# A change to a kernel

A Trainium2 kernel in raw Bass. Each change is traced through the code before it is run; then its result is given, and at the end why.

## The inputs

From the reference program:

~~~python
D_MODEL = 1024
BATCH = 1
SEQ = 512
DEPTH = 1
N_META = 16
POOL_WIDTH = D_MODEL // 2
POOL_WINDOWS = (2, 4, 8, 16)
POOL_GROUP = POOL_WIDTH // len(POOL_WINDOWS)
N_HEADS = 8
HEAD_DIM = 64
ATTN_WIDTH = N_HEADS * HEAD_DIM
Q_BLOCK = 128
RMS_EPS = 1e-6
IN_SIZES = (POOL_WIDTH, POOL_WIDTH, ATTN_WIDTH, ATTN_WIDTH, ATTN_WIDTH, ATTN_WIDTH, N_HEADS, D_MODEL, D_MODEL)
N_IN = 2 * POOL_WIDTH + 4 * ATTN_WIDTH + N_HEADS + 2 * D_MODEL
N_HEADS_2 = D_MODEL // HEAD_DIM
N_SB_HEADS = N_HEADS_2 // 2
N_CA_HEADS = N_HEADS_2 - N_SB_HEADS
D_SB = N_SB_HEADS * HEAD_DIM
D_CA = N_CA_HEADS * HEAD_DIM
D_IN = 3 * D_SB + 3 * D_CA
D_FF = 4 * D_MODEL
CHUNK = 64
LEFT_CHUNKS = 8
BAND = (LEFT_CHUNKS + 1) * CHUNK
REL_CLIP = 128
N_REL = 2 * REL_CLIP + 1
EPS = 1e-6
NEG_INF = -1e30
_drawn_inputs = setup_inputs
def setup_inputs(seed=0):
    out = dict(first_inputs(seed))
    for name, value in second_inputs(seed + 1).items():
        if name != "x":
            out[name + "_2"] = value
    return out
def setup_inputs(seed=0):
    import zlib
    import numpy as np
    out = dict(_drawn_inputs(seed))
    spreads = {}
    factors = {'meta_tokens': 3.465,
     'norm_g': 6.23,
     'final_norm_g': 2.872,
     'g_norm1_2': 8.0,
     'g_q_2': 8.0,
     'g_k_2': 8.0,
     'rel_bias_2': 8.0,
     'g_norm2_2': 8.0,
     'b_ada_2': 3.408}
    for name, (base, spread) in spreads.items():
        noise = np.random.default_rng([zlib.crc32(name.encode()), seed]).standard_normal(out[name].shape)
        drawn = base * np.exp(spread * noise) if base else spread * noise
        out[name] = __import__('jax').numpy.asarray(drawn.astype(out[name].dtype))
    for name, factor in factors.items():
        out[name] = (out[name] * factor).astype(out[name].dtype)
    return out
~~~

## The kernel

This version passes the check below. Parts that the changes do not touch are left out, as marked.

~~~python
from contextlib import ExitStack
import concourse.bass as bass
from concourse import mybir
F32 = mybir.dt.float32
F32R = mybir.dt.float32r
ALU = mybir.AluOpType
ACT = mybir.ActivationFunctionType
AX = mybir.AxisListType
D = 1024
SEQ = 512
META = 16
TOK = META + SEQ
UNIT = 2048
NEG = -1.0e30
EPS = 1e-6
NR, NH = 3, 2
# ... lines 17 to 39 stand in the diff
    out += [("rows", "w_in_2", kh, 1024) for kh in range(2)]
    for p in range(4):
        out.append(("cols", "w_in_2", 128 * p, 512 + 128 * p))
    for ch in range(2):
        for kh in (1, 0):
            out.append(("rows", "w_o_2", kh, 512 * ch))
    for q in range(4):
        for j in range(4):
            out.append(("cols", "w1_2", 1024 * q + 256 * j, 1024 * q + 256 * j + 128))
# ... lines 49 to 55 stand in the diff
def n_score(h, i):
    return 4 * h + 4 - i
def n_turn(h, j):
    return (5 * h if h in FG else 40 + 4 * (h - 8)) + 4 - j
# ... lines 60 to 74 left out
def beats_of(pieces, per_step, ready):
    flat, first = [], []
    for g, n in enumerate(per_step):
        first.append(len(flat))
        for _ in range(n):
# ... lines 80 to 93 stand in the diff
    over = [("half", 1), ("v", 5), ("za", 2), ("za", 4)] + [("ku", m + 1) for m in range(8)]
    for e_ in range(4):
        over += [("g", 4 * e_ + 2), ("g", 4 * e_ + 4), ("up", 4 * e_ + 4)]
    over += [("half", 2), ("out", 4), ("half", 3), ("out", 8), ("half", 4), ("vca", 4)]
# ... lines 98 to 103 left out
    with ExitStack() as ctx:
        def sb(name, shape, dt=F32, where=ctx):
            return where.enter_context(nc.sbuf_tensor(name, shape, dt))
        psum = ctx.enter_context(nc.psum_tensor("psum", [128, 8, 512], F32))
        bank = [psum[:, i, :] for i in range(8)]
        raw = sb("raw", [128, NR, UNIT])
        wh = sb("wh", [128, NH, UNIT], F32R)
        wl = sb("wl", [128, NH, UNIT], F32R)
# ... lines 112 to 116 left out
        ones = sb("ones", [128, TOK])
        blk = sb("blk", [128, 128])
        eps = sb("eps", [128, 1])
        mis = sb("mis", [128, 2112])
        gt = sb("gt", [128, 2, D])
# ... lines 122 to 136 stand in the diff
        wfb = sb("wfb", [128, 8, 128], where=first)
        wfh = sb("wfh", [128, 8, 128], F32R, where=first)
        wfl = sb("wfl", [128, 8, 128], F32R, where=first)
# ... lines 140 to 142 left out
        ub, us, pw = mis[:, 0:528], (mis[:, 528:1056], mis[:, 1056:1584]), mis[:, 1584:2096]
        za = gt.rearrange("p a b -> p (a b)").rearrange("p (a b) -> p a b", a=4)
# ... lines 145 to 152 left out
        y_sb = sb("y_sb", [128, 2, SEQ], where=b1)
        b1.close()
        z_raw = [sgt[:, SEQ * i:SEQ * i + SEQ] for i in range(4)]
        y_raw = [two[:, 0, :], two[:, 1, :], y_sb[:, 0, :], y_sb[:, 1, :]]
        w1 = ExitStack()
        x1 = sb("x1", [128, 4, D], where=w1)
        gf = sb("gf", [128, D], where=w1)
# ... lines 160 to 165 stand in the diff
        sg = sgt[:, 0:2048].rearrange("p (a b) -> p a b", a=4)
        b2 = ExitStack()
        v_ca = sb("v_ca", [128, 4, 8, 128], F32R, where=b2)
# ... lines 169 to 175 left out
        bt = (sgt[:, 0:512], sgt[:, 512:1024])
        gb = (sgt[:, 1024:1537], sgt[:, 1538:2051])
        sq = two
        qs = [(q_2[:, i, :], k_2[:, i, :]) for i in range(2)] + [(mis[:, 1024:1536], mis[:, 1536:2048])]
        w2 = ExitStack()
        x2 = sb("x1b", [128, 4, D], where=w2)
        xn2 = sb("xnb", [128, 4, D], where=w2)
        w2.close()
# ... lines 184 to 200 stand in the diff
        f_qk = {p: m for m, (kind, p) in enumerate(ORDER_1) if kind == "qk"}
        beats_f, first_f = beats_of(pieces_of(FG), [0] * 16 + [1] * 112 + [1, 2] * 16,
# ... lines 203 to 214 left out
        for b_, x_ in [*enumerate(beats_f), *enumerate(beats_s)]:
# ... lines 216 to 248 left out
        def small(h, i):
            c = 320 + 4 * (n_score(h, i) % 16)
            return sm[:, c:c + 1], sm[:, c + 1:c + 2], sm[:, c + 2:c + 3]
        def n_sb(h, i):
            return n_score(h, i) - 64
# ... lines 254 to 267 stand in the diff
            return (8 * ee + 4 + i) % 3
# ... lines 269 to 273 left out
        def _(e):
            todo = [0]
            def loads_to(last):
                while todo[0] <= min(last, len(units) - 1):
# ... lines 278 to 292 stand in the diff
            e.wait_ge(v["scan"], 1)
# ... lines 294 to 301 left out
            loads_to(7)
            for m in range(10):
                for b_ in range(first_f[16 * m], first_f[16 * m + 16]):
# ... lines 305 to 317 stand in the diff
            def table(h):
                if h > 9:
                    e.wait_ge(v["score"], n_score(h - 2, 0))
                e.dma_start(bt[h % 2], rel[h - 8]).then_inc(d[f"bt{h % 2}"], 16)
# ... lines 322 to 335 stand in the diff
                e.dma_start(x2[:, i, :], kept[i]).then_inc(d[f"y{i}"], 16)
            loads_to(len(units))
# ... lines 338 to 344 stand in the diff
                        e.wait_ge(t[name], count)
                    e.wait_ge(d[f"w{n % NR}"], 16 * (n // NR + 1))
                e.activation(wh[:, w % NH, 512 * c:512 * c + 512], raw_of(n, c), ACT.Copy).then_inc(a["wh"], 1)
            def slot(w, s_):
# ... lines 349 to 363 left out
            for kt in range(8):
                e.activation(hh[:, kt, 0:META], bank[4][:, 16 * kt:16 * kt + 16], ACT.Copy,
                             scale=c_ng[:, kt:kt + 1]).then_inc(a["hm"], 1)
            e.dma_start(pw, poolw).then_inc(d["pw"], 16)
            def h_first(kt):
                e.wait_ge(t["tp0"], kt + 1)
                e.activation(hh[:, kt, META:TOK], bank[(5, 6, 4)[kt % 3]], ACT.Copy,
                             scale=c_ng[:, kt:kt + 1]).then_inc(a["hh0"], 1)
# ... lines 372 to 389 left out
            for i in range(5):
                r = 128 if i < 4 else META
                e.wait_ge(t["v"], i + 1)
                if i == 0:
                    e.wait_ge(t["tp0"], 8)
                e.activation(v2[0:r, i, :, 0:64], bank[i if i < 4 else 7][0:r, :].rearrange("p (h c) -> p h c", h=8),
                             ACT.Copy).then_inc(a["v"], 1)
                if i in (0, 2):
# ... lines 398 to 404 stand in the diff
            e.activation(fe[:, :], fe[:, :], ACT.Exp, scale=-1.0).then_inc(a["f"], 1)
# ... lines 406 to 422 left out
            def sigmoids(h, i):
                n = 128 * (i + 1)
                gg = gb[n_score(h, i) % 2]
# ... lines 426 to 429 left out
                    e.wait_ge(v["pw"], n_sb(h, i) - 2)
# ... lines 431 to 433 left out
            def turned(h, j):
                _, ph, _, _, _ = head(h)
# ... lines 436 to 481 left out
            for n in range(steps_f):
# ... lines 483 to 492 left out
                if w < W_G and k == 7:
                    kind, p = ORDER_1[n // 16]
# ... lines 495 to 504 left out
                elif w < W_G and k == 15:
                    kind, p = ORDER_1[n // 16]
# ... lines 507 to 510 left out
                    else:
                        if p:
                            e.wait_ge(v["u"], p * (p + 3) // 2)
                        e.activation(ub.rearrange("p (a b) -> p a b", a=2), psum[:, 1:3, 0:264],
                                     ACT.Copy).then_inc(a["u"], 1)
                elif k % 8 == 7:
                    i = (n - 128) // 8
                    e.wait_ge(t["g"], i + 1)
                    e.wait_ge(v["yz"], i + 1)
# ... lines 520 to 537 stand in the diff
                    if ee == 0:
# ... lines 539 to 545 stand in the diff
                            e.wait_ge(v["m"], 6 * (ee - 1) + 3 * dd + s_ // 4 + 1)
                            e.activation(sg[:, i % 4, :], bank[g_bank(ee, 2 * dd + s_ // 4)],
                                         ACT.Sigmoid).then_inc(a["g"], 1)
# ... lines 549 to 555 stand in the diff
                        if n == 0:
                            e.wait_ge(t["value"], n_turn(7, -1))
                            e.wait_ge(v["turn"], n_turn(7, -1))
                        e.activation(mh[:, n, :], two[:, 0, :], ACT.Copy).then_inc(a["mh"], 1)
# ... lines 560 to 607 left out
            def inverse(p, sub):
                e.wait_ge(t["ss"], 2 * p + sub + 1)
                e.activation(sq[:, sub, :], bank[2], ACT.Ln, scale=1.0 / 64, bias=eps[:, :]).then_inc(a["ln"], 1)
            for n in range(steps_s):
# ... lines 612 to 618 stand in the diff
                    if k == 4:
                        inverse(n // 16 - 1, 1)
                        e.wait_ge(a["ln"], 2 * (n // 16))
                        e.activation(sq[:, :, :], sq[:, :, :], ACT.Exp, scale=-0.5).then_inc(a["sq_s"], 1)
# ... lines 623 to 637 left out
                elif 96 <= n < 160 and k % 8 == 7:
# ... lines 639 to 642 left out
                    e.activation(qs[(4 + p) % 3][sub], bank[sub], ACT.Copy,
                                 scale=(0.125, 1.0)[sub]).then_inc(a["q"], 1)
# ... lines 645 to 672 left out
            for q in range(4):
# ... lines 674 to 687 left out
                for m in range(4):
                    w = W_MLP + 8 * q + 4 + m
                    for s_ in range(8):
                        slot(w, s_)
                        if q == 3 and m % 2 and s_ % 2:
                            ch, i = m // 2, s_ // 2
                            e.wait_ge(v["x3"], 2 * (24 + 4 * ch + i) + 2)
                            e.dma_start(out[128 * i:128 * i + 128, 512 * ch:512 * ch + 512],
                                        x2[:, i, 512 * ch:512 * ch + 512]).then_inc(d["out"], 16)
            e.wait_ge(d["out"], 16 * 8)
# ... lines 698 to 722 stand in the diff
                src = xm[:, :] if i == 0 else xt[:, i - 1, :]
                e.wait_ge(g["rs0"], 2 * i + 2)
                e.tensor_scalar(src, src, sm[0:src.shape[0], 310 + i:311 + i], None, ALU.mult).then_inc(v["xn0"], 1)
            e.wait_ge(a["hm"], 8)
# ... lines 727 to 750 left out
            e.tensor_tensor(wfl[:, :, :], wfb[:, :, :], wfh[:, :, :].bitcast(F32), ALU.subtract).then_inc(v["wfl"], 1)
            for i in range(5):
# ... lines 753 to 757 left out
                if i in (1, 3):
# ... lines 759 to 766 stand in the diff
            e.wait_ge(a["f"], 3)
# ... lines 768 to 771 left out
            e.tensor_tensor_scan(fc[:, :], ones[:, :], fa[:, :], 0.0, ALU.mult, ALU.add).then_inc(v["scan"], 1)
# ... lines 773 to 778 left out
                        e.tensor_tensor(za[:, n, :], bank[n % 2], za[:, n, :], ALU.mult).then_inc(v["za"], 1)
# ... lines 780 to 783 left out
            def logits(h, i):
                n = 128 * (i + 1)
                mx, _, _ = small(h, i)
# ... lines 787 to 820 left out
                e.wait_ge(g["mask1"], 2 * n_sb(h, i))
# ... lines 822 to 900 left out
                    e.tensor_tensor(y_raw[p], y_raw[p], z_raw[p], ALU.mult).then_inc(v["yz"], 1)
                else:
                    e.wait_ge(a["yh"], p + 1)
                    e.tensor_tensor(al[:, p, :], y_raw[p], ah[:, p, :].bitcast(F32), ALU.subtract).then_inc(v["yl"], 1)
            for n in range(steps_f):
# ... lines 906 to 916 left out
                for p in range(4):
                    if n == (130, 133, 136, 140)[p]:
                        pool_gate(p, 0)
                    if n == (132, 135, 138, 142)[p]:
# ... lines 921 to 940 stand in the diff
                e.wait_ge(a["g"], 4 * ee + i + 1)
                if i % 2 == 0:
                    if n:
                        e.wait_ge(a["mh"], n)
# ... lines 945 to 953 left out
                e.tensor_tensor(ml[:, n, :], two[:, 0, :], mh[:, n, :].bitcast(F32), ALU.subtract).then_inc(v["ml"], 1)
            for ee in range(4):
                for dd in range(2):
                    w = W_G + 3 * ee + dd
                    if ee == 0:
# ... lines 959 to 969 stand in the diff
                        merge_lower(2 * ee + s_ // 4)
            def residual_1(ch, i):
                o = x1[:, i, 512 * ch:512 * ch + 512]
# ... lines 973 to 975 left out
                e.tensor_tensor(o, bank[OUT_BANK[ch][i]], o, ALU.add).then_inc(v["x1"], 1)
# ... lines 977 to 988 left out
                    e.tensor_scalar(xn[:, i, :], xi, sm[:, 388 + i:389 + i], None, ALU.mult).then_inc(v["xn1"], 1)
            for w in range(W_OUT, W_VCA):
                for k in range(16):
# ... lines 992 to 995 left out
                    if w == W_VCA - 1 and k in (10, 14):
                        norm_1(k // 4 - 2, 0)
            norm_1(2, 0)
# ... lines 999 to 1030 stand in the diff
                    i = k // 4
                    e.wait_ge(a["vca"], i + 1)
                    e.tensor_tensor(v_ca[:, i, :, 64:128], bank[(4, 5, 7, 6)[i]].rearrange("p (h c) -> p h c", h=8),
                                    v_ca[:, i, :, 0:64].bitcast(F32), ALU.subtract).then_inc(v["vca"], 1)
            for n in range(steps_s):
# ... lines 1036 to 1042 stand in the diff
                    for sub in range(2):
                        e.wait_ge(v["q"], 2 * p + sub + 1)
                        e.tensor_tensor(qs[p % 3][sub], qs[p % 3][sub], sq[:, sub, :], ALU.mult).then_inc(v["qn"], 1)
                for b_ in range(first_s[n], first_s[n + 1]):
                    beat(beats_s, b_)
                if n < 64 and k % 8 == 7:
                    p, sub = n // 16, k // 8
                    e.wait_ge(a["sq"], 2 * p + sub + 1)
# ... lines 1051 to 1057 stand in the diff
                                    ALU.mult).then_inc(v["q"], 1)
                elif 80 <= n < 96 and k % 4 == 3:
                    i = k // 4
                    e.wait_ge(a["vsb"], i + 1)
# ... lines 1062 to 1065 left out
            def add_gated(j, bk, ready, n, ch, i, sem):
                o = x2[:, i, 512 * ch:512 * ch + 512]
# ... lines 1068 to 1077 stand in the diff
                    e.wait_ge(d[f"y{i}"], 32)
                e.tensor_tensor(dst, bank[bk], gt[:, j, 512 * ch:512 * ch + 512], ALU.mult).then_inc(sem, 1)
                e.wait_ge(sem, 2 * n + 1)
                e.tensor_tensor(o, o, dst, ALU.add).then_inc(sem, 1)
# ... lines 1082 to 1085 left out
            for w in range(W_O + 1, W_MLP):
                for k in range(16):
                    if k % 2:
                        slot(w, k // 2)
                    if w != W_O + 2 and k % 4 == 3:
                        ch = (w - W_O) // 2
                        add_gated(0, k // 4 + 4 * ch, t["o"], 4 * ch + k // 4, ch, k // 4, v["x2"])
                    if w == W_MLP - 1 and k in (10, 14):
                        norm_2(k // 4 - 2)
# ... lines 1095 to 1101 stand in the diff
                    e.wait_ge(v["sl"], n - 1)
                else:
# ... lines 1104 to 1110 left out
            for q in range(4):
                for j in range(4):
# ... lines 1113 to 1119 stand in the diff
                            square_lo(8 * q + 2 * j)
                    if w == W_MLP:
# ... lines 1122 to 1133 left out
        def _(e):
# ... lines 1135 to 1160 left out
            def mask_sb(h, i):
                p, gg = block_p(h, i), gb[n_score(h, i) % 2]
                n = p.shape[1]
                e.wait_ge(a["sig"], n_sb(h, i))
                e.affine_select(out=p[:, n - 128:n], in_=p[:, n - 128:n], compare_op=ALU.is_gt, fill=0.0, base=0,
                                pattern=[[-1, 128]], channel_multiplier=1).then_inc(g["mask1"], 1)
# ... lines 1167 to 1182 stand in the diff
                rstd(a["n2"], i, 388 + i, 128, g["rs2"])
            e.wait_ge(v["m"], 24)
            for i in range(2):
                e.memset(gb[i][:, 512:513], 1.0).then_inc(g["gb"], 1)
# ... lines 1187 to 1195 left out
        def _(e):
# ... lines 1197 to 1304 left out
            def turn(h, j):
# ... lines 1306 to 1309 left out
                    e.wait_ge(v["pw"], n_sb(h, i0))
                else:
                    e.wait_ge(a["norm"], n_score(h, i0))
                if prev:
                    e.wait_ge(v["turn"], prev)
                elif bk == 3:
                    e.wait_ge(v["v"], 4)
# ... lines 1317 to 1323 stand in the diff
                                      ident[:, :])
                ins.then_inc(t["turn"], 1)
            def value(h, j):
                _, ph, pl, vals, _ = head(h)
                i0, rows, w_ = max(j, 0), (128 if j >= 0 else META), 512 - 128 * max(j, 0)
# ... lines 1329 to 1339 left out
                e.matmul(bank[7][:, 128 * i0:512], lhs, ph[0:rows, PT[j]:PT[j] + w_], start=(j == 3), stop=False,
                         skip_group_check=True)
                e.matmul(bank[7][:, 128 * i0:512], lhs, pl[0:rows, PT[j]:PT[j] + w_], start=False,
                         stop=(j == LAST_J[h]), skip_group_check=True).then_inc(t["value"], 1)
            def beat(x_):
                if x_ is None:
                    return
                kind, h, i = x_
# ... lines 1348 to 1393 left out
            for i in range(4):
                w = W_G + i // 2
                for k in range(8):
# ... lines 1397 to 1411 left out
                    for b_ in range(first_f[n], first_f[n + 1]):
# ... lines 1413 to 1441 stand in the diff
                    e.wait_ge(a["g"], 4 * ee + i + 1)
                else:
                    e.wait_ge(v["m"], 3 * (2 * ee + (i - 4) // 2) + i % 2 + 1)
            for ee in range(4):
                for i in range(4) if ee else ():
                    w = W_G + 3 * ee + i // 2
# ... lines 1448 to 1455 stand in the diff
                    bank_free(8 * ee + 4 + i)
                    e.wait_ge(v["wl"], 4 * w + i + 1)
                    if ee == 0:
                        e.wait_ge(v["ol"] if i % 2 else v["yl"], 4)
                    for k in range(4):
# ... lines 1461 to 1477 stand in the diff
                            if i == 0:
                                e.wait_ge(v["wl"], 4 * w + k + 1)
                                if ch == 0:
                                    e.wait_ge(v["ml"], 4 * kh + k + 1)
# ... lines 1482 to 1514 left out
            for n in range(steps_s):
# ... lines 1516 to 1550 left out
                else:
# ... lines 1552 to 1559 left out
                    if i == 0:
                        e.wait_ge(v["wl"], 4 * w + c + 1)
                        if c == 0:
                            e.wait_ge(v["ol"], 8)
# ... lines 1564 to 1578 stand in the diff
            for b_ in range(first_s[steps_s], end_s):
# ... lines 1580 to 1632 left out
def kernel(x, meta_tokens, norm_g, w_in, b_forget, pool_w, pool_scale, w_up_pool, w_up_attn, w_out, final_norm_g,
# ... lines 1634 to 1639 left out
    def columns(v):
        return np.ascontiguousarray(np.asarray(v).reshape(-1, 128).T)
    def packed(unit):
        kind, name, p, q = unit
        if kind == "cols":
            w = a[name]
            both = np.concatenate([w[:, p:p + 128], w[:, q:q + 128]], 1)
# ... lines 1647 to 1654 stand in the diff
    f = np.tile(a["w_in"][:, C_F:C_F + 8], (1, 16)).reshape(8, 128, 128).transpose(1, 0, 2)
    far = np.clip(384 + np.arange(128)[:, None] - np.arange(512)[None, :], -128, 128) + 128
    rel = np.asarray(rel_bias_2)[0][:, far]
    arrays = {
        "x": np.asarray(x)[0],
        "meta": np.asarray(meta_tokens),
        "wall": np.stack([packed(u) for u in plan()]),
        "wf": f,
# ... lines 1663 to 1673 stand in the diff
    nc = bacc.Bacc("TRN2", target_bir_lowering=False, num_devices=1, dynamic_dma_scratch_size=1024)
    args = [nc.dram_tensor("in_" + n, v.shape, mybir.dt.from_np(v.dtype), kind="ExternalInput").ap()
# ... lines 1676 to 1680 left out
~~~

## The check

Each version is built for the chip and then run in the instruction-level simulator with its race detector on. The run must end, and the outputs must be finite and agree with the reference within bounds. A version can fail by a data race, a semaphore race, a deadlock, NaN or inf, wrong values, a read of memory that it has not written, or a refusal by the build. The simulator fills memory that was never written with NaN and refuses most reads of bytes that still belong to an earlier tile.

## Change 1, to the kernel above

~~~diff
--- before.py
+++ after.py
@@ -17,23 +17,17 @@
 C_U, C_ZP, C_Q, C_K, C_V, C_ZA, C_F, C_GP, C_GA = 0, 512, 1024, 1536, 2048, 2560, 3072, 3080, 4104
 ORDER_1 = (("qk", 0), ("qk", 1), ("uz", 0), ("qk", 2), ("uz", 1), ("qk", 3), ("uz", 2), ("uz", 3))
 def plan():
-    ada = [("ada", "w_ada_2", kt, g) for g in range(3) for kt in range(8)]
     out = [("rows", "w_in", kh, C_V) for kh in range(2)]
     out += [("cols", "w_in", C_ZA + 256 * j, C_ZA + 256 * j + 128) for j in range(2)]
     for kind, p in ORDER_1:
         a, b = (C_Q, C_K) if kind == "qk" else (C_ZP, C_U)
         out.append(("cols", "w_in", a + 128 * p, b + 128 * p))
     for e in range(4):
-        n = ((0, 1, 1), (2, 2, 2), (0, 2, 2), (2, 2, 0))[e]
-        for i, d in enumerate((2 * e, 2 * e + 1)):
-            out.append(("cols", "w_in", C_GP + 128 * d, C_GA + 128 * d))
-            out += [ada.pop(0) for _ in range(n[i])]
+        out += [("cols", "w_in", C_GP + 128 * d, C_GA + 128 * d) for d in (2 * e, 2 * e + 1)]
         out.append(("up", "", e, 0))
-        out += [ada.pop(0) for _ in range(n[2])]
     for ch in range(2):
         for kh in range(2):
             out.append(("rows", "w_out", kh, 512 * ch))
-            out += [ada.pop(0) for _ in range(2)]
     out += [("rows", "w_in_2", kh, 2560) for kh in range(2)]
     for p in range(4):
         out.append(("cols", "w_in_2", 1536 + 128 * p, 2048 + 128 * p))
@@ -49,7 +43,6 @@
         for ch in range(2):
             for kh in range(2):
                 out.append(("rows", "w2_2", 2 * q + kh, 512 * ch))
-    assert not ada
     return out
 FG, CA, SB = range(8), range(8, 16), range(16, 24)
 LAST_J = {h: -1 if h in FG else 0 for h in range(24)}
@@ -80,14 +73,12 @@
             flat.append(pieces.pop(0) if pieces and ready(pieces[0]) <= g else None)
     first.append(len(flat))
     return flat + pieces + [None] * 6, first
-def program(nc, x, meta, wall, wf, poolw, params, fng, bada, rel, out):
+def program(nc, x, meta, wall, wf, poolw, params, fng, wada, crow_in, rel, out):
     units = plan()
     crows = nc.dram_tensor("c_rows", (8, TOK), F32, kind="Internal").ap()
     kept = nc.dram_tensor("x_kept", (4, 128, D), F32, kind="Internal").ap()
-    at_unit = [n for n, u in enumerate(units) if u[0] != "ada"]
-    ada_before = [[n for n in range(at_unit[w - 1] + 1 if w else 0, at_unit[w])] for w in range(len(at_unit))]
-    ada_index = {n: a for a, n in enumerate(n for n, u in enumerate(units) if u[0] == "ada")}
-    NW = len(at_unit)
+    gates = nc.dram_tensor("gate_rows", (2, D), F32, kind="Internal").ap()
+    NW = len(units)
     W_V, W_ZA, W_1, W_G = 0, 2, 4, 12
     W_OUT = 24
     W_VCA, W_CA, W_VSB, W_SB, W_O, W_MLP = 28, 30, 34, 36, 40, 44
@@ -122,15 +113,15 @@
         sgt = sb("sgt", [128, 2056])
         two = sb("two", [128, 2, SEQ])
         tmp = sb("tmp", [128, 2, SEQ])
-        cols = sb("cols", [128, 4, 8])
-        prm = sb("prm", [128, 39])
-        cact = sb("cact", [128, 8])
+        cols = sb("cols", [128, 2, 8])
+        prm = sb("prm", [128, 79])
+        mod = sb("mod", [128, 48])
         half = sb("half", [128, 16])
         sm = sb("sm", [128, 512])
         ccol = sb("ccol", [128, 4, 8])
-        acc = mis[:, 0:2048]
-        c_ng, c_ps, c_g1, c_g2, c_c, c_gqk, c_bf = (prm[:, 0:8], prm[:, 8:12], prm[:, 12:20], prm[:, 20:28],
-                                                    prm[:, 28:36], prm[:, 36:38], prm[:, 38:39])
+        crow, products = mis[:, 0:1024], mis[:, 1024:2048]
+        c_ng, c_ps, c_g1, c_g2, c_gqk, c_bf, c_bada = (prm[:, 0:8], prm[:, 8:12], prm[:, 12:20], prm[:, 20:28],
+                                                       prm[:, 28:30], prm[:, 30:31], prm[:, 31:79])
         first = ExitStack()
         xt = sb("xt", [128, 4, D], where=first)
         xm = sb("xm", [META, D], where=first)
@@ -160,6 +151,7 @@
         w1a = ExitStack()
         mh = sb("mh", [128, 8, SEQ], F32R, where=w1a)
         ml = sb("ml", [128, 8, SEQ], F32R, where=w1a)
+        wa = sb("wa", [128, 2, D], where=w1a)
         w1a.close()
         xn = sb("xn", [128, 4, D], where=w1)
         w1.close()
@@ -184,17 +176,17 @@
         s2 = (sgt[:, 0:512], sgt[:, 512:1024])
         def sems(of, *names):
             return {n: ctx.enter_context(nc.semaphore(of + n)) for n in names}
-        d = sems("dma_", "w0", "w1", "w2", "xm", "small", "wf", "pw", "x0", "x1", "x2", "x3", "c", "cb0", "cb1", "bada",
-                 "y0", "y1", "y2", "y3", "gf", "k0", "k1", "k2", "k3", "bt0", "bt1", "out")
-        t = sems("pe_", "half", "tpm", "tp0", "v", "f", "tpc", "za", "qz", "ku", "y", "g", "up", "ada", "out", "tp1",
+        d = sems("dma_", "w0", "w1", "w2", "xm", "small", "wf", "pw", "x0", "x1", "x2", "x3", "c", "cb0", "cb1", "wa0", "wa1", "crow",
+                 "y0", "y1", "y2", "y3", "gf", "g0", "g1", "gt0", "gt1", "k0", "k1", "k2", "k3", "bt0", "bt1", "out")
+        t = sems("pe_", "half", "tpm", "tp0", "v", "f", "tpc", "za", "qz", "ku", "y", "g", "up", "out", "tp1",
                  "vca", "pq", "ss", "vsb", "o", "tp2", "w1", "w2", "score", "turn", "value")
-        a = sems("act_", "wh", "sq0", "hm", "hh0", "wfh", "v", "f", "cact", "za", "q", "k", "z", "u", "zs", "yh", "g", "mh",
-                 "ada", "n1", "n2", "hh1", "vca", "sq", "ln", "sq_s", "vsb", "n3", "hh2", "r", "sh",
+        a = sems("act_", "wh", "sq0", "hm", "hh0", "wfh", "v", "f", "crow", "za", "q", "k", "z", "u", "zs", "yh", "g", "mh",
+                 "n1", "n2", "hh1", "vca", "sq", "ln", "sq_s", "vsb", "n3", "hh2", "r", "sh",
                  "exp", "norm", "sig", "sig1", "turn", "o", "oh")
-        v = sems("dve_", "wl", "xn0", "hm", "hl0", "wfl", "v", "f", "scan", "cact", "cc", "za", "u", "y", "yz", "yl", "m",
-                 "ml", "acc", "ada", "x1", "xk", "xn1", "t1", "hl1", "vca", "q", "qn", "vsb", "x2", "xn2", "t2", "hl2",
+        v = sems("dve_", "wl", "xn0", "hm", "hl0", "wfl", "v", "f", "scan", "crow", "cc", "za", "u", "y", "yz", "yl", "m",
+                 "ml", "tile", "mod", "ada", "x1", "xk", "xn1", "t1", "hl1", "vca", "q", "qn", "vsb", "x2", "xn2", "t2", "hl2",
                  "r2", "sl", "x3", "score", "max", "rcp", "scan_s", "pw", "turn", "o", "oz", "ol")
-        g = sems("pool_", "const", "rs0", "acc", "rs1", "rs2", "rs3", "mask", "mask1", "bt", "gb")
+        g = sems("pool_", "const", "rs0", "rs1", "rs2", "rs3", "mask", "mask1", "bt", "gb")
         def raw_of(n, c):
             return raw[:, n % NR, 512 * c:512 * c + 512]
         steps_f = 16 * 10
@@ -254,14 +246,12 @@
         def ends(x):
             return x is not None and x[0] == "V" and x[2] == LAST_J[x[1]]
         UPPER, LOWER = {0: 0, 1: 1, 3: 2, 5: 3}, {2: 0, 4: 1, 6: 2, 7: 3}
-        def ada_slot(w, slot):
-            if w + 1 >= NW:
-                return []
-            todo = [(n, c) for n in ada_before[w + 1] for c in range(4)]
-            return [x_ for k, x_ in enumerate(todo) if k * 8 // len(todo) == slot]
-        ADA_OVER = {W_G + 6: 0, W_G + 11: 1, W_CA: 2}
-        ADA_BANK = {(0, 0): 3, (1, 0): 6, (2, 0): 3, (2, 1): 6, (3, 0): 7, (4, 0): 2, (5, 0): 3, (5, 1): 6}
-        N_ADA = {(0, 0): 1, (1, 0): 2, (2, 0): 3, (2, 1): 4, (3, 0): 5, (4, 0): 6, (5, 0): 7, (5, 1): 8}
+        tiles_of = {}
+        for w_ in range(W_G + 2, W_OUT + 3):
+            for s_ in (3, 7) if w_ < W_OUT and (w_ - W_G) % 3 == 2 else (1, 3, 5, 6) if w_ >= W_OUT else (1, 2, 4, 6, 7):
+                if len(tiles_of) < 48:
+                    tiles_of[w_, s_] = len(tiles_of)
+        assert len(tiles_of) == 48
         def g_bank(ee, i):
             return (8 * ee + i) % 3
         def up_bank(ee, i):
@@ -278,15 +268,8 @@
                     n = todo[0]
                     todo[0] += 1
                     if n >= NR:
-                        if n - NR in ada_index:
-                            e.wait_ge(v["acc"], 4 * ada_index[n - NR] + 4)
-                        else:
-                            e.wait_ge(v["wl"], 4 * at_unit.index(n - NR) + 4)
+                        e.wait_ge(v["wl"], 4 * (n - NR) + 4)
                     e.dma_start(raw[:, n % NR, :], wall[n]).then_inc(d[f"w{n % NR}"], 16)
-                    if n in ada_index and units[n][2] == 0:
-                        gg = units[n][3]
-                        e.wait_ge(g["acc"], gg + 1)
-                        e.dma_start(acc[0:1, :], bada[gg:gg + 1, :]).then_inc(d["bada"], 16)
             for i in range(4):
                 e.dma_start(xt[:, i, :], x[128 * i:128 * i + 128, :]).then_inc(d[f"x{i}"], 16)
             loads_to(5)
@@ -305,13 +288,13 @@
                     x_ = beats_f[b_]
                     if x_ and x_[0] == "S" and x_[2] == 0 and x_[1] + 2 in FG:
                         row_of_c(x_[1] + 2)
-                loads_to(at_unit[W_1 + m + 1] + NR)
+                loads_to(W_1 + m + 1 + NR)
             e.wait_ge(v["ol"], 4)
             e.wait_ge(t["value"], n_turn(7, -1))
             for i in range(4):
                 e.dma_start(x1[:, i, :], x[128 * i:128 * i + 128, :]).then_inc(d[f"y{i}"], 16)
             e.dma_start(gf[:, :], fng.to_broadcast([128, D])).then_inc(d["gf"], 16)
-            loads_to(at_unit[W_VCA] + NR)
+            loads_to(W_VCA + NR)
             for i in range(4):
                 e.wait_ge(v["xk"], i + 1)
                 e.dma_start(kept[i], x1[:, i, :]).then_inc(d[f"k{i}"], 16)
@@ -322,14 +305,14 @@
             e.wait_ge(v["m"], 24)
             table(8)
             table(9)
-            loads_to(at_unit[W_CA] + NR)
+            loads_to(W_CA + NR)
             for m in range(10):
                 for b_ in range(first_s[16 * m], first_s[16 * m + 16]):
                     x_ = beats_s[b_]
                     if x_ and x_[0] == "S" and x_[2] == 0 and x_[1] + 2 in CA:
                         table(x_[1] + 2)
-                loads_to(at_unit[W_CA + m + 1] + NR)
-            loads_to(at_unit[W_O + 1] + NR)
+                loads_to(W_CA + m + 1 + NR)
+            loads_to(W_O + 1 + NR)
             e.wait_ge(t["value"], n_turn(23, 0))
             for i in range(4):
                 e.wait_ge(d[f"k{i}"], 16)
@@ -338,7 +321,7 @@
         @block.scalar
         def _(e):
             def upper(w, c):
-                n = at_unit[w]
+                n = w
                 if c == 0:
                     if w >= NH:
                         name, count = over[w - NH]
@@ -398,7 +381,6 @@
                     upper(2, i // 2)
             upper(2, 2)
             upper(2, 3)
-            e.activation(sm[:, 300:308], c_c, ACT.Sigmoid).then_inc(a["cact"], 1)
             e.wait_ge(v["f"], 2)
             e.activation(fe[:, :], fa[:, :], ACT.Abs).then_inc(a["f"], 1)
             e.wait_ge(a["f"], 1)
@@ -520,18 +502,8 @@
                     e.activation(sg[:, i, :], bank[i % 3], ACT.Sigmoid).then_inc(a["g"], 1)
             for b_ in range(first_f[steps_f], end_f):
                 beat(beats_f, b_)
-            def ada_rows(w, s_):
-                if s_ != 4 or w not in ADA_OVER:
-                    return
-                for which in (2 * ADA_OVER[w], 2 * ADA_OVER[w] + 1):
-                    if which not in (2, 5):
-                        continue
-                    for c in range(2):
-                        e.wait_ge(t["ada"], N_ADA[which, c])
-                        if which == 2 and c == 0:
-                            e.wait_ge(v["ol"], 4)
-                        e.activation(gt[:, which // 3, 512 * c:512 * c + 512], bank[ADA_BANK[which, c]],
-                                     ACT.Copy).then_inc(a["ada"], 1)
+            e.wait_ge(d["crow"], 16)
+            e.activation(products, crow, ACT.Sigmoid).then_inc(a["crow"], 1)
             for ee in range(4):
                 for dd in range(2):
                     w = W_G + 3 * ee + dd
@@ -539,7 +511,6 @@
                         continue
                     for s_ in range(8):
                         slot(w, s_)
-                        ada_rows(w, s_)
                         if s_ % 4 == 3:
                             i = 4 * ee + 2 * dd + s_ // 4
                             e.wait_ge(t["g"], i + 1)
@@ -549,7 +520,6 @@
                 w = W_G + 3 * ee + 2
                 for s_ in range(8):
                     slot(w, s_)
-                    ada_rows(w, s_)
                     if s_ % 4 == 3:
                         n = 2 * ee + s_ // 4
                         e.wait_ge(v["m"], 3 * n + 3)
@@ -612,7 +582,6 @@
                 w, k = W_CA + n // 16, n % 16
                 if k % 2:
                     slot(w, k // 2)
-                    ada_rows(w, k // 2)
                 if 16 <= n < 80:
                     if k == 2:
                         inverse(n // 16 - 1, 0)
@@ -698,25 +667,27 @@
         @block.vector
         def _(e):
             def lower(w, c):
-                n = at_unit[w]
+                n = w
                 e.wait_ge(a["wh"], 4 * w + c + 1)
                 cs = slice(512 * c, 512 * c + 512)
                 e.tensor_tensor(wl[:, w % NH, cs], raw_of(n, c), wh[:, w % NH, cs].bitcast(F32),
                                 ALU.subtract).then_inc(v["wl"], 1)
-            def add_up(n, c):
-                kt, third = units[n][2], units[n][3]
-                if c == 0:
-                    e.wait_ge(d[f"w{n % NR}"], 16 * (n // NR + 1))
-                    if kt == 0:
-                        e.wait_ge(d["bada"], 16 * (third + 1))
-                if kt:
-                    e.wait_ge(v["acc"], 4 * (ada_index[n] - 1) + c + 1)
-                cs = slice(512 * c, 512 * c + 512)
-                e.scalar_tensor_tensor(acc[:, cs], raw_of(n, c), cact[:, kt:kt + 1], acc[:, cs], ALU.mult,
-                                       ALU.add).then_inc(v["acc"], 1)
+            def sum_up(m):
+                e.wait_ge(d[f"wa{m % 2}"], 16 * (m // 2 + 1))
+                e.wait_ge(v["tile"], m) if m else e.wait_ge(v["crow"], 1)
+                e.tensor_tensor_reduce(out=products, in0=wa[:, m % 2, :], in1=crow, scale=1.0, scalar=0.0,
+                                       op0=ALU.mult, op1=ALU.add, accum_out=sm[:, m:m + 1]).then_inc(v["tile"], 1)
+                if m % 24 == 23:
+                    s_ = m // 24
+                    e.wait_ge(v["tile"], m + 1)
+                    e.tensor_tensor(mod[:, 24 * s_:24 * s_ + 24], sm[:, 24 * s_:24 * s_ + 24],
+                                    c_bada[:, 24 * s_:24 * s_ + 24], ALU.add).then_inc(v["mod"], 1)
+                    e.wait_ge(v["mod"], s_ + 1)
+                    e.scalar_tensor_tensor(cols[:, s_, :], mod[:, 24 * s_ + 8:24 * s_ + 16], 1.0, (c_g1, c_g2)[s_],
+                                           ALU.add, ALU.mult).then_inc(v["ada"], 1)
             def slot(w, s_):
-                for n, c in ada_slot(w, s_):
-                    add_up(n, c)
+                if (w, s_) in tiles_of:
+                    sum_up(tiles_of[w, s_])
                 if s_ in LOWER and w + 1 < NW:
                     lower(w + 1, LOWER[s_])
             for i in range(5):
@@ -759,8 +730,6 @@
                     lower(2, i // 2)
             lower(2, 2)
             lower(2, 3)
-            e.wait_ge(a["cact"], 1)
-            e.tensor_tensor(cact[:, :], c_c, sm[:, 300:308], ALU.mult).then_inc(v["cact"], 1)
             e.wait_ge(t["f"], 2)
             e.tensor_scalar(fa[:, 0:META], bank[6][:, 0:META], c_bf, None, ALU.add).then_inc(v["f"], 1)
             e.tensor_scalar(fa[:, META:TOK], bank[5], c_bf, None, ALU.add).then_inc(v["f"], 1)
@@ -921,20 +890,8 @@
                         pool_gate(p, 1)
             for b_ in range(first_f[steps_f], end_f):
                 beat(beats_f, b_)
-            def ada_cols(w, s_):
-                if s_ != 4 or w not in ADA_OVER:
-                    return
-                for which in (2 * ADA_OVER[w], 2 * ADA_OVER[w] + 1):
-                    if which in (2, 5):
-                        continue
-                    j = {0: 0, 1: 1, 3: 2, 4: 3}[which]
-                    src = bank[ADA_BANK[which, 0]][:, 0:16].rearrange("p (a b) -> p a b", b=2)[:, :, 0]
-                    e.wait_ge(t["ada"], N_ADA[which, 0])
-                    if which in (0, 3):
-                        e.tensor_copy(cols[:, j, :], src).then_inc(v["ada"], 1)
-                    else:
-                        e.scalar_tensor_tensor(cols[:, j, :], src, 1.0, c_g1 if which == 1 else c_g2, ALU.add,
-                                               ALU.mult).then_inc(v["ada"], 1)
+            e.wait_ge(a["crow"], 1)
+            e.tensor_tensor(crow, crow, products, ALU.mult).then_inc(v["crow"], 1)
             def merge(ee, i):
                 n = 2 * ee + i // 2
                 e.wait_ge(t["up"], 4 * ee + i + 1)
@@ -959,11 +916,9 @@
                         continue
                     for s_ in range(8):
                         slot(w, s_)
-                        ada_cols(w, s_)
                 w = W_G + 3 * ee + 2
                 for s_ in range(8):
                     slot(w, s_)
-                    ada_cols(w, s_)
                     if s_ % 2:
                         merge(ee, s_ // 2)
                     if s_ % 4 == 3:
@@ -999,32 +954,32 @@
             norm_1(3, 0)
             for i in range(4):
                 norm_1(i, 1)
-            def h_mod(kt, j, tp, up, done, mod):
+            def h_mod(kt, j, tp, up, done):
                 if kt < 8:
                     e.wait_ge(tp, kt + 1)
                     if kt == 0:
-                        e.wait_ge(v["ada"], mod)
+                        e.wait_ge(v["ada"], j + 1)
                     if kt > 1:
                         e.wait_ge(up, kt - 1)
                     elif kt == 0 and j == 0:
                         e.wait_ge(a["mh"], 8)
                     elif kt == 0:
                         e.wait_ge(v["qn"], 8)
-                    e.tensor_scalar(two[:, kt % 2, :], bank[kt % 4], cols[:, j + 1, kt:kt + 1], cols[:, j, kt:kt + 1],
-                                    ALU.mult, ALU.add).then_inc(v["t1"] if j == 0 else v["t2"], 1)
+                    e.tensor_scalar(two[:, kt % 2, :], bank[kt % 4], cols[:, j, kt:kt + 1],
+                                    mod[:, 24 * j + kt:24 * j + kt + 1], ALU.mult, ALU.add).then_inc(v["t1"] if j == 0 else v["t2"], 1)
                     e.wait_ge(up, kt + 1)
                     e.tensor_tensor(hl[:, kt, 0:SEQ], two[:, kt % 2, :], hh[:, kt, 0:SEQ].bitcast(F32),
                                     ALU.subtract).then_inc(done, 1)
             for kt in range(4):
-                h_mod(kt, 0, t["tp1"], a["hh1"], v["hl1"], 2)
+                h_mod(kt, 0, t["tp1"], a["hh1"], v["hl1"])
             for k in range(16):
                 if k in (4, 8, 12):
-                    h_mod(3 + k // 4, 0, t["tp1"], a["hh1"], v["hl1"], 2)
+                    h_mod(3 + k // 4, 0, t["tp1"], a["hh1"], v["hl1"])
                 if k % 2:
                     slot(W_VCA, k // 2)
             for k in range(16):
                 if k == 0:
-                    h_mod(7, 0, t["tp1"], a["hh1"], v["hl1"], 2)
+                    h_mod(7, 0, t["tp1"], a["hh1"], v["hl1"])
                 if k % 2:
                     slot(W_VCA + 1, k // 2)
                 if k % 4 == 3:
@@ -1036,7 +991,6 @@
                 w, k = W_CA + n // 16, n % 16
                 if k % 2:
                     slot(w, k // 2)
-                    ada_cols(w, k // 2)
                 if 16 <= n < 80 and k == 6:
                     p = n // 16 - 1
                     e.wait_ge(a["sq_s"], p + 1)
@@ -1051,7 +1005,7 @@
                     if sub == 0 and p == 0:
                         e.wait_ge(v["xn1"], 4)
                     if sub == 0 and p == 2:
-                        e.wait_ge(t["ada"], 8)
+                        e.wait_ge(v["tile"], 48)
                     if sub == 0 and p == 3:
                         e.wait_ge(t["score"], n_score(9, 0))
                     e.tensor_scalar(qs[p % 3][sub], bank[sub], c_gqk[:, sub:sub + 1], (0.125, 1.0)[sub], ALU.mult,
@@ -1068,10 +1022,10 @@
                 dst = tmp[:, n % 2, :]
                 e.wait_ge(ready, n + 1)
                 if n == 0 and j == 0:
-                    e.wait_ge(a["ada"], 2)
+                    e.wait_ge(d["gt0"], 16)
                     e.wait_ge(v["ol"], 12)
                 elif n == 0:
-                    e.wait_ge(a["ada"], 4)
+                    e.wait_ge(d["gt1"], 16)
                 if n >= 2:
                     e.wait_ge(sem, 2 * n - 2)
                 if j == 0 and ch == 0:
@@ -1095,7 +1049,7 @@
             norm_2(2)
             norm_2(3)
             for kt in range(4):
-                h_mod(kt, 2, t["tp2"], a["hh2"], v["hl2"], 4)
+                h_mod(kt, 1, t["tp2"], a["hh2"], v["hl2"])
             def square(n):
                 e.wait_ge(a["r"], n + 1)
                 if n >= 2:
@@ -1113,7 +1067,7 @@
                     w = W_MLP + 8 * q + j
                     for s_ in range(8):
                         if w == W_MLP and 1 <= s_ <= 4:
-                            h_mod(3 + s_, 2, t["tp2"], a["hh2"], v["hl2"], 4)
+                            h_mod(3 + s_, 1, t["tp2"], a["hh2"], v["hl2"])
                         slot(w, s_)
                         if s_ == 3 and w != W_MLP:
                             square(8 * q + 2 * j)
@@ -1167,16 +1121,29 @@
                 e.wait_ge(a["sig1"], n_sb(h, i))
                 e.affine_select(out=gg[:, 384:512], in_=gg[:, 384:512], compare_op=ALU.is_gt, fill=1.0, base=0,
                                 pattern=[[-1, 128]], channel_multiplier=1).then_inc(g["mask1"], 1)
+            def gate_rows(s_):
+                e.wait_ge(v["mod"], s_ + 1)
+                for c in (0, 4):
+                    e.dma_start(gates[s_, 128 * c:128 * c + 512].rearrange("(c p) -> p c", p=128),
+                                mod[:, 24 * s_ + 16 + c:24 * s_ + 20 + c],
+                                allow_slow_non_contiguous=True).then_inc(d[f"g{s_}"], 16)
+                e.wait_ge(d[f"g{s_}"], 32)
+                e.dma_start(gt[:, s_, :], gates[s_:s_ + 1, :].to_broadcast([128, D])).then_inc(d[f"gt{s_}"], 16)
             for x_ in beats_f:
                 if x_ and x_[0] == "S":
                     mask_fg(*x_[1:])
             e.wait_ge(t["y"], 4)
             e.wait_ge(v["u"], 14)
-            e.memset(acc, 0.0).then_inc(g["acc"], 1)
-            e.wait_ge(t["ada"], 2)
-            e.memset(acc, 0.0).then_inc(g["acc"], 1)
-            e.wait_ge(t["ada"], 5)
-            e.memset(acc, 0.0).then_inc(g["acc"], 1)
+            e.dma_start(crow, crow_in.to_broadcast([128, D])).then_inc(d["crow"], 16)
+            e.wait_ge(t["value"], n_turn(7, -1))
+            e.wait_ge(v["ol"], 4)
+            for m in range(48):
+                if m > 1:
+                    e.wait_ge(v["tile"], m - 1)
+                e.dma_start(wa[:, m % 2, :], wada[m]).then_inc(d[f"wa{m % 2}"], 16)
+                if m == 26:
+                    gate_rows(0)
+            gate_rows(1)
             for i in range(4):
                 rstd(a["n1"], i, 384 + i, 128, g["rs1"])
             for i in range(4):
@@ -1317,7 +1284,7 @@
                 if bk == 3 and n == after_vsb:
                     e.wait_ge(v["vsb"], 4)
                 if h == 8 and j == 3:
-                    e.wait_ge(a["ada"], 4)
+                    e.wait_ge(v["vca"], 4)
                 for i in range(i0, 4):
                     o = off(h, i) + (m + 128 * j if j >= 0 else 0)
                     ins = e.transpose(bank[bk][:, 128 * (i - i0):128 * (i - i0) + 128], head(h)[0][:, o:o + 128],
@@ -1413,29 +1380,6 @@
                         beat(beats_f[b_])
             for b_ in range(first_f[steps_f], end_f):
                 beat(beats_f[b_])
-            def ada(w, s_):
-                if s_ != 4 or w not in ADA_OVER:
-                    return
-                for which in (2 * ADA_OVER[w], 2 * ADA_OVER[w] + 1):
-                    o = 1024 * (which % 2)
-                    e.wait_ge(v["acc"], 32 * (which // 2 + 1))
-                    if which == 0:
-                        e.wait_ge(v["turn"], n_turn(7, -1))
-                    if which == 2:
-                        e.wait_ge(v["ada"], 2)
-                    if which == 5:
-                        e.wait_ge(v["vca"], 4)
-                    if which in (2, 5):
-                        for c in range(2):
-                            e.matmul(bank[ADA_BANK[which, c]], ones[:, 0:128],
-                                     acc[:, o + 512 * c:o + 512 * c + 512], start=True,
-                                     stop=True).then_inc(t["ada"], 1)
-                        continue
-                    for c in range(8):
-                        ins = e.matmul(bank[ADA_BANK[which, 0]][:, 2 * c:2 * c + 2],
-                                       acc[:, o + 128 * c:o + 128 * c + 128], ones[:, 0:2], start=(c == 0),
-                                       stop=(c == 7), skip_group_check=True)
-                    ins.then_inc(t["ada"], 1)
             def bank_free(n):
                 ee, i = (n - 3) // 8, (n - 3) % 8
                 if i < 4:
@@ -1448,8 +1392,6 @@
                     bank_free(8 * ee + i)
                     for k in range(8):
                         ins = by_cols(w, i % 2, k, bank[g_bank(ee, i)], META, SEQ, k == 0, k == 7, i % 2 == 0)
-                        if k % 2 and k < 7:
-                            ada(w, 4 * (i % 2) + k // 2)
                     ins.then_inc(t["g"], 1)
                 w = W_G + 3 * ee + 2
                 for i in range(4):
@@ -1461,17 +1403,15 @@
                         o, kt = 512 * i + 128 * k, 4 * (i % 2) + k
                         ins = three(bank[up_bank(ee, i)], wh[:, w % NH, o:o + 128], wl[:, w % NH, o:o + 128],
                                     ah[:, kt, :], al[:, kt, :], k == 0, k == 3)
-                        if k == 1:
-                            ada(w, 2 * i)
                     ins.then_inc(t["up"], 1)
             for ch in range(2):
                 for kh in range(2):
                     w = W_OUT + 2 * ch + kh
                     for i in range(4):
                         if kh == 0 and ch == 0 and i == 0:
-                            e.wait_ge(v["ada"], 3)
+                            e.wait_ge(v["m"], 22)
                         if kh == 0 and ch == 0 and i == 3:
-                            e.wait_ge(a["ada"], 2)
+                            e.wait_ge(v["turn"], n_turn(7, -1))
                         if kh == 0 and ch == 1 and i == 0:
                             e.wait_ge(v["m"], 24)
                         for k in range(4):
@@ -1564,15 +1504,13 @@
                     ins = by_rows(w, c, 4 + c, bank[i], (ah, al), 128 * i, 128, c == 0, False)
                     if k == 15:
                         ins.then_inc(t["half"], 1)
-                if k % 2:
-                    ada(w, k // 2)
                 if 16 <= n < 80 and k in (1, 3):
                     p, sub = n // 16 - 1, k // 2
                     e.wait_ge(a["sq"], 2 * p + sub + 1)
                     if p or sub:
                         e.wait_ge(a["ln"], 2 * p + sub)
                     else:
-                        e.wait_ge(v["ada"], 4)
+                        e.wait_ge(v["hl1"], 7)
                     e.matmul(bank[2], blk[:, :], sq[:, sub, :], start=True, stop=True).then_inc(t["ss"], 1)
                 for b_ in range(first_s[n], first_s[n + 1]):
                     beat(beats_s[b_])
@@ -1647,8 +1585,6 @@
             return both.reshape(8, 128, 256).transpose(1, 0, 2).reshape(128, UNIT)
         if kind == "rows":
             return a[name][512 * p:512 * p + 512, q:q + 512].reshape(4, 128, 512).transpose(1, 0, 2).reshape(128, UNIT)
-        if kind == "ada":
-            return a[name][128 * p:128 * p + 128, UNIT * q:UNIT * q + UNIT]
         tiles = [a[s][:, 128 * d:128 * d + 128].reshape(4, 128, 128).transpose(1, 0, 2).reshape(128, 512)
                  for d in (2 * p, 2 * p + 1) for s in ("up", "ua")]
         return np.concatenate(tiles, 1)
@@ -1663,11 +1599,12 @@
         "poolw": np.asarray(pool_w)[0].transpose(1, 0, 2).reshape(128, 512),
         "params": np.concatenate([
             columns(np.asarray(norm_g)[0]), columns(np.asarray(pool_scale)[0]), columns(np.asarray(g_norm1_2)[0]),
-            columns(np.asarray(g_norm2_2)[0]), columns(np.asarray(c_2)[0]),
+            columns(np.asarray(g_norm2_2)[0]),
             np.stack([np.tile(np.asarray(g_q_2)[0], 2), np.tile(np.asarray(g_k_2)[0], 2)], 1),
-            np.tile(np.asarray(b_forget)[0], 16).reshape(128, 1)], 1),
+            np.tile(np.asarray(b_forget)[0], 16).reshape(128, 1), columns(np.asarray(b_ada_2)[0])], 1),
         "fng": np.asarray(final_norm_g).reshape(1, D),
-        "bada": np.asarray(b_ada_2)[0].reshape(3, UNIT),
+        "wada": a["w_ada_2"].T.reshape(48, 128, D),
+        "crow": np.asarray(c_2).reshape(1, D),
         "rel": rel,
     }
     arrays = {n: np.ascontiguousarray(v) for n, v in arrays.items()}
~~~

### Trace

1. Hunks in order.
- `plan`: the "ada" units and the assert go.
- `program`: takes `wada` and `crow_in`; adds DRAM `gates`; unit index equals `w`.
- SBUF: `cols` [128,2,8], `prm` 79 wide, `mod` [128,48]; `cact` and `acc` go; `crow` and `products` are the halves of `mis[:,0:2048]`; `wa` [128,2,D] is in `w1a`.
- Semaphores: wa0, wa1, crow, g0, g1, gt0, gt1, tile and mod are new.
- `tiles_of` replaces `ada_slot` and the ada bank tables.
- Sync: load indices; bada loads go.
- Scalar: sigmoid of `crow` into `products`; gate copies go.
- Vector: `sum_up`, the `crow` product, `h_mod` operands; waits on tile, gt0 and gt1.
- Pool: `gate_rows`, the crow load, 48 `wa` loads.
- PE: ada matmuls go; replacement waits v.m 22, v.turn, v.vca 4, v.hl1 7.
- Host: packing of params, wada and crow.

2. `tiles_of` by hand. w=14 gives 2 tiles; 15 and 16 give 10 (12); 17 gives 2 (14); 18 and 19 reach 24; 20 reaches 26; 21 and 22 reach 36; 23 reaches 38; 24 reaches 42; 25 reaches 46; 26 takes s=1 and s=3, giving 48. The index rises in slot order. The first `norm_1` shown is at w=27 (`w == W_VCA - 1`), so all tiles precede it.

3. Ring `wa`. Pool waits `v["tile"] >= m - 1` before load m>1. For m=2 that is tile 0 consumed, the previous holder of slot 0. For m=25 it needs 24; for m=47 it needs 46, tile 45, slot 1. Vector waits `16 * (m // 2 + 1)`: m=0 needs 16 on wa0, m=25 needs 208 on wa1, m=47 needs 384. Can two loads in flight share a semaphore? Load m is issued only after tile m-2, which waited for its own full count. No.

4. Does `gate_rows(0)` at m==26 deadlock? Loads up to 26 are issued. Vector can finish tile 23 and add bias, giving mod 1, with no later load. Pool then waits only for its own DMAs. `gate_rows(1)` needs mod 2, after tile 47, whose load is already issued. No cycle.

5. `gate_rows` data. Two DMAs, c=0 and c=4, each write 512 words of `gates[s_]` from mod columns 24s+16+c to +19+c. Both increment g{s}, and `wait_ge(d[f"g{s_}"], 32)` is the full total, so no partial count passes. The Trainium skill's DMA page says only the full count means landed, and that a dependent DMA must wait for it; this one does. Short runs give 512 descriptors per DMA, 32 per engine plus completion; the split looks sized for the small scratch. How the builder treats the ring is not visible.

6. Old data in `gt`. It aliases `za`. Pool waited `v["ol"] >= 4` before the loop, the same condition the removed scalar copy used. The readers wait gt0 16 and gt1 16. Closed.

7. `mis`. Pool waits t.y 4 and v.u 14, as the removed memset did, then loads `crow`. Scalar waits crow 16 before writing `products`, so it inherits that order over `pw` and `us`. Vector waits a.crow 1, rewrites `crow`, and tile 0 waits v.crow 1. Later tiles wait on the previous tile. The product is c*sigmoid(c), as before. `qs[2]` lies over `products`; its first writer is vector, after v.tile 48.

8. Where does `wa` lie? Offsets in w1: x1 0 to 16384, gf to 20480, mh to 36864, ml to 53248, wa to 61440. `xn` takes 20480 to 36864, so it does not meet `wa`. Earlier tenants: Pool waits the last value and ol 4, as the x1 loads do; the last value matmul is behind the turned copies it reads. `y_sb` was read by the pool gating, whose calls sit at steps up to about 142, before the trailing beats. Later b2 tenants are written after hl1 work, behind tile 48 on vector. The exact lines of b1 and b2 are left out.

9. Space. Printed permanent buffers: raw 24576, wh and wl 32768, ones 2112, blk 512, eps 4, mis 8448, gt 8192, sgt 8224, two and tmp 8192, cols 64, prm 316, mod 192, half 64, sm 2048, ccol 128, totalling 95840. Five lines left out appear to hold hh, hl (33792), ah, al (32768) and an identity (512). That makes 162912, plus 61440 = 224352. With 224 KiB less the 1024 of DMA scratch, 228352, about 4000 bytes remain past the end of `wa`. The permanent growth is 256 bytes. It fits on this estimate; the hidden shapes are an assumption.

10. Numbers. `w_ada_2.T.reshape(48,128,D)` puts output 128m+p on partition p; the reduce over 1024 gives `sm[:,m]`. `columns(b_ada)` is [128,48] in the same order. params: 8+4+8+8+2+1+48 = 79, matching the slices. mod columns 0:8 are shift, 8:16 scale, 16:24 gate, matching old `which` 0, 1, 2. `(scale+1)*g` goes to `cols[s]`; `h_mod` uses it with shift `mod[24j+kt]`. Its wait `v["ada"] >= j+1` covers mod too, since ada follows the wait on mod.

11. `sum_up` hazards. The bias add waits tile m+1 and the cols op waits mod s+1, so the same-engine reads are fenced. Inputs `wa` and `crow` are both SBUF from partition 0, so no quadrant mismatch. Columns 0:48 of `sm` do not meet the visible uses at 300 and above.

12. PSUM waits. Old ada banks were 3, 6, 7, 2. Out i==3 now waits the last turn copy, the condition that the first ada matmul used for banks 3 and 6. Bank 7, if taken at i 0 to 2, was freed by ol 4, which PE waited on at ee==0. v.m 22 covers up(3,0), up(3,1) and up(3,2), in banks 1, 2, 0; ch 1 waits 24. The `OUT_BANK` table itself is left out. The ss matmul into bank 2: last tenant is transpose kt=6, read by `h_mod(6)`, and hl1 7 follows that read. Turn of head 8: bank 3 last held kt=7, read before vca on vector, and bank 6 is read by vca 4. `v["vca"] >= 4` closes both.

13. Loads. `loads_to(17)` at m=9 waits wl of unit 14, lowered in w=13, within the steps. `loads_to(31)` needs unit 28, lowered in w=27. `loads_to(44)` needs unit 41, lowered in w=40. No wait points ahead of its producer. Semaphores grow by four, to about 150.

14. Weighing. No fault is found. The riskiest new access is the `wa` load over old attention data, closed by `e.wait_ge(t["value"], n_turn(7, -1))` with `v["ol"]` 4. What remains is space and unseen uses of sm 0:48. The forecast is a pass.

Verdict before the run: it passes the check (chance of passing: 82 in 100).

### Result

The version failed with a data race.

~~~text
RaceCondition: Single-core race (core 0)
READ(y_sb) without proper synchronization with prior op WRITE(wa) that updates dma_wa1 to 16, but this READ only waited on dma_wa1 >= 0. The prior op is SDMA packets on SWDGE queue 0 (qPoolDynamic) engines 0,1,2,3,4,5,6,7,8,9,10,11,12,13,14,15 (#2 on engine 0).
Prior Instruction I-4609 :  PL DMACopy out=[dt.float32@wa_set+1024:[[2048, 128], [1, 1024]]] in=[dt.float32@in_wada_set+131072:[[1024, 128], [1, 1024]]] queue=qPoolDynamic mode=Copy oob_is_err=True cce_op=AluOpType.bypass single_packet=False ant_dge_precooked=False  update:S[dma_wa1]+=16
Current Instruction I-2617 : DVE TensorTensor wait:S[act_zs]>=3 out=[dt.float32@y_sb_set:[[1024, 128], [1, 512]]] in=[dt.float32@y_sb_set:[[1024, 128], [1, 512]], dt.float32@sgt_set+1024:[[2056, 128], [1, 512]]] op=AluOpType.mult  update:S[dve_yz]++1
~~~

## Trying a fix

The current instruction is the Vector multiply of `y_raw[2]`, the first half of `y_sb`, that signals `dve_yz` after `act_zs>=3`. The prior one is Pool's load m=1: source offset 131072 is 1*128*1024, destination `wa` slot 1, counted by `dma_wa1`. `wa` in `w1a` reuses bytes of `y_sb`. Pool gates the load on the last value matmul and `v["ol"]` 4. Both follow attention, whose beats likely end near step 128; pool gating runs at steps 130 to 142, so neither wait covers it. The new `wa` loads set this off. A repair must order them after every use of `y_sb`, scalar's `yh` copies included. The last reads are the subtractions signalling `yl`, each behind `yh`; one wait for four before the loop covers pairs 2 and 3.

~~~diff
--- before.py
+++ after.py
@@ -1138,4 +1138,5 @@
             e.wait_ge(t["value"], n_turn(7, -1))
             e.wait_ge(v["ol"], 4)
+            e.wait_ge(v["yl"], 4)
             for m in range(48):
                 if m > 1:
~~~

`yl` reaches 4 only after the multiply, the scalar copy and the subtraction of each pair, so no load can meet `y_sb`. Those producers use no `wa` tile, so the added wait closes no cycle, and space and counts are unchanged. What remains is what the first race may have hidden: another left-out tenant under `wa`, a use of `sm[:, 0:48]`, or a replaced wait for a PSUM bank. A pass is likelier than not. Chance of passing: 77 in 100.

The patched version passed the check.

The patched version passed, so the check finds no fault left in it; it was not run on a chip. The added `e.wait_ge(v["yl"], 4)` cures the fault. It holds load m=0 as well, although the message names only slot 1. What it gives up is any start of the first two loads before the pool outputs are finished. The step at which attention ends was a guess at left-out lines, and the cure does not rest on it.

## Why change 1 failed

A write into reused bytes must be ordered after every earlier read and write of those bytes. The p=3 increment of `v["yl"]` comes from the subtraction that reads `y_raw[p]` last, after the wait for `a["yh"]`. The Trainium skill states that VectorE is strict FIFO, so four increments put every earlier `y_raw` access behind them.

The kernel before the change had no `wa`. Its first printed `mh` write waits for `v["m"]`, which needs `t["up"]`, and those matmuls wait for `v["yl"]` 4. By the offsets of step 8, `mh` and `ml` also end below `wa`.

A chip could be harmed (not run): the DMA can replace pool outputs with `wada` values, and the product can overwrite the tile.

The trace in hindsight. Step 8 went wrong. It named the right tenant, then closed on "`y_sb` was read by the pool gating, whose calls sit at steps up to about 142, before the trailing beats". That assumes that the increment of `v["ol"]` to 4 lies among the trailing beats. Nothing printed says so, and the loop also runs beats inside the steps.

The printed code gave a warning. PE uses `e.wait_ge(v["ol"] if i % 2 else v["yl"], 4)`, two separate counts for attention and pool outputs, and Pool took only `ol`. The exact placement of the buffers and of the last `ol` increment is in lines left out, but the missing wait was visible.

Step 14 repeated the error by calling the `wa` load closed with `t["value"]` and `v["ol"]`. Recounting the 48 tiles, the 79 parameter columns and the net growth of four semaphores gives the trace's numbers. The patched version passed with one added line, so the check showed no second fault behind the first.

To carry over. When a new DMA buffer is placed over space freed by several producers, list every old tenant and show that its last reads and writes are ordered before the load. A count that covers one branch (`ol`) does not cover its sibling (`yl`) unless an order between them, by program order or by waits, is shown.
